# A change to a kernel

A Trainium2 kernel in raw Bass. Each change is traced through the code before it is run; then its result is given, and at the end why.

## The inputs

From the reference program:

~~~python
D_MODEL = 1024
BATCH = 1
SEQ = 512
DEPTH = 2
CHUNK = 64
MEM_LEN = 256
N_A_LAYERS = DEPTH // 2
N_B_LAYERS = DEPTH - N_A_LAYERS
MEM_HEADS = 4
MEM_HEAD_DIM = 64
MEM_W = MEM_HEADS * MEM_HEAD_DIM
MAIN_W = D_MODEL - MEM_W
CONV_W = MAIN_W
CONV_K = 3
DIFF_HEAD_DIM = 64
DIFF_HEADS = MAIN_W // (2 * DIFF_HEAD_DIM)
DIFF_QK = DIFF_HEADS * DIFF_HEAD_DIM
ROPE_DIM = DIFF_HEAD_DIM // 4
ROPE_THETA = 500000.0
D_FF = 4 * D_MODEL
Q_BLOCK = 128
EPS = 1e-6
SUBLN_EPS = 1e-5
DEPTH_2 = 1
D_MIX = D_MODEL
CONV_CH = D_MIX // 2
CONV_GROUPS = 8
CONV_WIDTH = 31
SB_HEADS = 8
SB_HEAD_DIM = 64
SB_WIDTH = SB_HEADS * SB_HEAD_DIM
D_FF_2 = int(math.ceil((8 * D_MODEL / 3) / 256) * 256)
IN_COLS = 2 * CONV_CH + 3 * SB_WIDTH
_drawn_inputs = setup_inputs
def setup_inputs(seed=0):
    out = dict(first_inputs(seed))
    for name, value in second_inputs(seed + 1).items():
        if name != "x":
            out[name + "_2"] = value
    return out
def setup_inputs(seed=0):
    import zlib
    import numpy as np
    out = dict(_drawn_inputs(seed))
    spreads = {}
    factors = {'norm_mlp': 3.811,
     'b_q_norm': 8.0,
     'b_subln': 45.368,
     'kv_norm': 5.144,
     'k_norm': 8.0,
     'mem_norm': 8.0,
     'mem_q_norm': 8.0,
     'mem_k_norm': 8.0,
     'conv_b_2': 22.424,
     'conv_ln_g_2': 117.511,
     'conv_ln_b_2': 200.0,
     'g_pre_mix_2': 8.0,
     'attn_norm_g_2': 64.0,
     'g_post_mix_2': 31.494,
     'g_pre_ffn_2': 24.734,
     'g_post_ffn_2': 34.996}
    for name, (base, spread) in spreads.items():
        noise = np.random.default_rng([zlib.crc32(name.encode()), seed]).standard_normal(out[name].shape)
        drawn = base * np.exp(spread * noise) if base else spread * noise
        out[name] = __import__('jax').numpy.asarray(drawn.astype(out[name].dtype))
    for name, factor in factors.items():
        out[name] = (out[name] * factor).astype(out[name].dtype)
    return out
~~~

## The kernel

This version passes the check below. Parts that the changes do not touch are left out, as marked.

~~~python
import itertools
import math
import numpy as np
import concourse.bass as bass
from concourse import mybir
ALU = mybir.AluOpType
ACT = mybir.ActivationFunctionType
AX = mybir.AxisListType
F32 = mybir.dt.float32
F32R = mybir.dt.float32r
BF16 = mybir.dt.bfloat16
T = 512
D = 1024
# ... lines 14 to 19 left out
NEG = -1e30
# ... lines 21 to 48 left out
def constants():
# ... lines 50 to 54 left out
    chunk = np.where(i[None, :] // 64 <= i[:, None] // 64, 0.0, NEG).astype(np.float32)
# ... lines 56 to 64 left out
    def wait_ge(self, sem, value):
        if value > self.met.get(sem.name, 0):
            self.e.wait_ge(sem, value)
            self.met[sem.name] = value
class Chunk:
    def __init__(self, first, ks, n, tiles, at):
        self.first, self.ks, self.n, self.tiles, self.at = first, ks, n, tiles, at
        self.kts = [len(k) for k in ks]
        self.last = first + len(ks) - 1
def build(nc, cols, ins, out):
    sems = {}
    def S(name):
        if name not in sems:
            sems[name] = nc.alloc_semaphore(f"s_{name}")
        return sems[name]
# ... lines 80 to 92 left out
    banks = [nc.alloc_psum_tensor(f"ps{b}", [128, 512], F32) for b in range(8)]
    X = sb([128, 4, D])
    Ah, Al = sb([128, 8, T], F32R), sb([128, 8, T], F32R)
    a_off, b_off = top[0] - 32768, top[0]
    Bh, Bl = sb([128, 8, T], F32R), sb([128, 8, T], F32R)
# ... lines 98 to 108 left out
    FS = sb([128, 16])
# ... lines 110 to 118 left out
        def take(shape, dt=F32):
            t = place(shape, dt, at[0])
            at[0] += size(shape, dt)
            assert at[0] <= 229344, at[0]
            return t
        take.at = at
        return take
    r_end = 229344 - 4096
    SQ = place([128, D], F32, r_end)
# ... lines 128 to 130 left out
    SL, CH = {}, {}
    n_at = [0]
    def slab(parts, r0, kt, gain=None):
        src, at = [], 0
        for w, c0, n in parts:
            src.append((w[r0:r0 + kt * 128, c0:c0 + n].rearrange("(k p) c -> p k c", p=128), at, n))
            at += n
        slabs.append((src, kt, at, gain, r0 // 128))
        return len(slabs) - 1
    def chunk(parts, ks, tiles=4, gain=None):
        first = len(slabs)
        for k in ks:
            slab(parts, 128 * k[0], len(k), gain)
        c = Chunk(first, ks, sum(p[2] for p in parts), tiles, n_at[0])
        n_at[0] += tiles - 1
        return c
    def by(per, rows=8):
        return [list(range(k, min(k + per, rows))) for k in range(0, rows, per)]
    W = ins
    for l in range(2):
        CH["mem", l] = chunk([(W["w_mem_kv"][l], 0, 512)], by(2), tiles=2)
    CH["qm"] = chunk([(W["a_w_in"][0], 2304, 256)], by(4))
    for j in range(6):
        for c, c0 in enumerate((768, 1536, 0)):
            SL["gate", 3 * j + c] = slab([(W["a_w_in"][0], c0 + j * 128, 128)], 0, 8)
    for l in range(2):
        if l == 0:
            for n in range(2):
                CH["wo", 0, n] = chunk([(W["w_o"][0], 512 * n, 512)], by(2))
        else:
            wq, wkv, wo = W["b_w_q"][0], W["w_kv"], W["w_o"][1]
            CH["qb"] = chunk([(wq, 256, 128), (wq, 640, 384)], by(2), gain="mix1")
            CH["kb"] = chunk([(wkv, 256, 128), (wkv, 640, 128), (wkv, 1280, 256)], by(2), gain="kv")
            CH["qa"] = chunk([(wq, 0, 256), (wq, 384, 256)], by(2), gain="mix1")
            CH["ka"] = chunk([(wkv, 0, 256), (wkv, 384, 256)], by(2), gain="kv")
            CH["va"] = chunk([(wkv, 768, 512)], by(2), gain="kv")
            CH["o1", 0] = chunk([(wo, 0, 512)], [[6, 7], [4, 5]])
            CH["o1", 1] = chunk([(wo, 512, 512)], [[6, 7], [4, 5], [0, 1]])
            CH["o2", 0] = chunk([(wo, 0, 512)], [[0, 1], [2, 3]])
            CH["o2", 1] = chunk([(wo, 512, 512)], [[2, 3]])
        for g in range(4):
            for m in range(8):
                SL["up", l, 8 * g + m] = slab([(W["w_up"][l], (8 * g + m) * 128, 128)], 0, 8)
            for n in range(2):
                CH["down", l, g, n] = chunk([(W["w_down"][l][1024 * g:1024 * g + 1024, :], 512 * n, 512)], by(2))
    w2 = W["w_in_2"][0]
    IN_FIRST = ["g0", "v0", "g3", "v3", "g1", "v1", "g2", "v2", "q0", "k0", "q1", "k1"]
    IN_LATER = ["q2", "k2", "q3", "k3"]
    IN_COL = {"v": 0, "g": 512, "q": 1024, "k": 1536}
    def in_tile(x):
        SL["in", x] = slab([(w2, IN_COL[x[0]] + 128 * int(x[1]), 128)], 0, 8)
    for x in IN_FIRST:
        in_tile(x)
# ... lines 184 to 199 stand in the diff
    def tile_of(c, t):
        return (S("w_used"), c.last + 1) if t == c.tiles - 1 else (S("n_tile"), c.at + t + 1)
    JOB = {n: i for i, n in enumerate(("mem", "mix0", "mlp0", "mix1", "mlp1", "pre_mix", "pre_ffn"))}
    RES = {("wo", 0): 0, ("mlp", 0): 8, ("o1", 0): 40, ("o1", 1): 44, ("o2", 0): 48, ("o2", 1): 52, ("mlp", 1): 56}
    STAT = {n: i for i, n in enumerate(("mem", "mix0", "mlp0", "mix1", "mlp1", "pre_mix", "pre_ffn"))}
    SQN = {n: max(4 * i - 2, 0) for n, i in STAT.items()}
    def x_ready(job, t):
# ... lines 207 to 210 left out
        if job == "pre_ffn":
# ... lines 212 to 220 left out
    def attention_steps(slots, u0, every, after=0):
# ... lines 222 to 229 left out
    PLAN_A = [[] for _ in range(38)]
# ... lines 231 to 352 left out
        for step in [s for slot in plan for s in slot]:
# ... lines 354 to 376 left out
    A.quad, A.after = {}, {}
    for i, a in enumerate(A.head):
        A.quad[a] = i % 2
        A.after[a] = USE[("A",) + list(A.head)[i - 2]] + 1 if i >= 2 else 0
    take = region()
    HSQ = take([128, 12, 64])
    KS = take([128, 2, 2, 256])
# ... lines 384 to 388 left out
    take = region(x_off)
# ... lines 390 to 400 left out
    take = region()
# ... lines 402 to 429 left out
    CC = [(place([128, T], F32R, a_off + 16384 + 4096 * h), place([128, T], F32R, a_off + 18432 + 4096 * h))
# ... lines 431 to 443 left out
    def values_of(g, kb):
        x, h, _ = heads_of(g)
# ... lines 446 to 455 left out
    take = region()
# ... lines 457 to 472 left out
    assert take.at[0] <= r_end, (take.at[0], r_end)
    SPh, SPl, ATh, ATl = (place([128, NC], F32R, b_off + 4 * NC * q) for q in range(4))
    LN_ = place([128, NC], F32, b_off + 16 * NC)
    OSs = [place([128, T], F32, b_off + 20 * NC + 2048 * q) for q in range(2)]
    OQ, TN = SQ[:, 0:512], SQ[:, 512:1024]
    M2h, M2l = Ah, Al
# ... lines 479 to 485 stand in the diff
    assert take.at[0] <= r_end
    def zap(z, c):
        o = 256 * (c == 3)
        return banks[3 * z + min(c, 2)][:, o:o + T - QS0[c]]
    def in_done(x):
        return (S("glu"), GLU.index(int(x[1])) + 1) if x[0] == "v" else (S("in_ev"), EV.index(x) + 1)
    def out_of_7(step):
        kind = step[0]
        if kind == "tile":
            return in_done(step[1])
        if kind == "cv":
            return S("cv_ev"), step[1] + 1
        if kind == "pt":
            return S("pair_n"), step[1] + 1
# ... lines 500 to 505 stand in the diff
            e.dma_start(MEMX[:, t, :], ins["mem"][0, 128 * t:128 * t + 128, :]).then_inc(S(f"memx{t}"), 16)
        for i, (parts, kt, n, _, _) in enumerate(slabs):
            if i == 2:
                for t in range(4):
                    e.dma_start(X[:, t, :], ins["x"][0, 128 * t:128 * t + 128, :]).then_inc(S(f"x{t}"), 16)
            q.wait_ge(S("w_lo"), 2 * (i - N_RAW) + 2)
            dst = RAW[i % N_RAW][:, 0:kt * n].rearrange("p (k c) -> p k c", k=kt)
            for src, c0, c in parts:
                e.dma_start(dst[:, :, c0:c0 + c], src).then_inc(S(f"w_raw{i % N_RAW}"), 16)
        for t in range(4):
            q.wait_ge(S("post_dve"), 5 + t + 1)
            e.dma_start(out[0, 128 * t:128 * t + 128, 0:512], X[:, t, 0:512]).then_inc(S("stored"), 16)
        q.wait_ge(S("stored"), 16 * 8)
    def gpsimd_program(e):
# ... lines 520 to 553 left out
        def rope(buf, t):
# ... lines 555 to 572 left out
            TTT(x2, x2, tr[:, :, 0:8], ALU.add).then_inc(S("roped"), 1)
# ... lines 574 to 583 left out
        for step in PLAN_C:
# ... lines 585 to 588 left out
            elif step[0] == "cv":
                taps = CV_GROUPS[step[1]]
                for part in ([k for k in taps if k < 16], [k for k in taps if k >= 16]):
# ... lines 592 to 594 left out
                    q.wait_ge(S("w_used"), SL["in", "k3"] + 1)
# ... lines 596 to 603 left out
        q.wait_ge(S("values"), 8)
        q.wait_ge(S("mix_lo"), 4)
        q.wait_ge(S("pair_lo"), 4)
        e.dma_start(GP[:, :], ins["g_post_mix_2"].broadcast_to([128, D])).then_inc(S("gp"), 16)
        def post(c):
            for t in range(3):
                q.wait_ge(S("post_v"), 8 * c + 2 * t + 2)
                TTT(X[:, t, 512:1024], TF[:, t, 512:1024], X[:, t, 512:1024], ALU.add).then_inc(S("post_pool"), 1)
        post(0)
        q.wait_ge(S("post_dve"), 5)
        q.wait_ge(S("post_v"), 8)
        e.dma_start(GP[:, :], ins["g_post_ffn_2"].broadcast_to([128, D])).then_inc(S("gp"), 16)
        post(1)
    def tensor_program(e):
# ... lines 618 to 620 left out
        def next_slab():
            i = at["slab"]
            at["slab"] += 1
            q.wait_ge(S("w_lo"), 2 * i + 2)
            return i, WH[i % N_SPLIT], WL[i % N_SPLIT]
        def mm3(ps, lh, ll, rh, rl, start, stop, skip=False):
            k = dict(skip_group_check=True) if skip else {}
            mm(ps, lh, rh, start=start, stop=False, **k)
            mm(ps, lh, rl, start=False, stop=False, **k)
            return mm(ps, ll, rh, start=False, stop=stop, **k)
        def no_step(*a):
            pass
        def tile_t(xh, xl, job, bank, free, turn=no_step, step=no_step):
            i, wh, wl = next_slab()
# ... lines 635 to 645 left out
        def tile_n(c, xh, xl, ready, b0, free, turn=no_step, step=no_step, behind=no_step, done=0):
            n, order = c.n, [k for ks in c.ks for k in ks]
            for j, ks in enumerate(c.ks):
                if j < done:
                    continue
                i, wh, wl = next_slab()
                for t in range(c.tiles):
                    a = slice(t * 128, t * 128 + 128)
                    for r, k in enumerate(ks):
                        turn(j, t, r)
                        ready(k)
                        if k == order[0]:
                            free(t)
                        m = mm3(banks[b0 + t][:, 0:n], xh[:, k, a], xl[:, k, a], wh[:, r * n:r * n + n],
                                wl[:, r * n:r * n + n], k == order[0], k == order[-1])
                    if t == c.tiles - 1:
                        m.then_inc(S("w_used"), 1)
                    elif k == order[-1]:
                        m.then_inc(S("n_tile"), 1)
                    if t % 2 == 1:
                        step(2 * j + t // 2)
                    behind(j, t)
        def turned(job):
            return lambda k: q.wait_ge(S("turn_lo"), 8 * JOB[job] + k + 1)
        def turn(src, job, k, ts, last):
            for t in ts:
                q.wait_ge(*x_ready(job, t))
                i = e.transpose(banks[4 + k % 4][:, 128 * t:128 * t + 128], src[:, t, 128 * k:128 * k + 128], IDENT)
            if last:
                i.then_inc(S("turn_ps"), 1)
        def turn_first(src, job, tiles=4):
            for ts in (range(tiles - 1), (tiles - 1,)):
                for k in range(4):
                    turn(src, job, k, ts, ts[-1] == tiles - 1)
        def turn_next(src, job, k, tiles=4):
# ... lines 681 to 684 left out
        def turn_in_chunk(src, job, tiles=4):
            return lambda j, t, k: (turn_next(src, job, 4 + 2 * t + k, tiles) if j == 0 and 2 * t + k < 4 else None)
        def spread(x, job):
# ... lines 688 to 762 left out
            def step(h):
                for s in A.plan[2 * n + h]:
                    mem_step(A, *s)
# ... lines 766 to 772 left out
        def into_residual(key, xh, xl, ready, base, b0=(4, 0)):
# ... lines 774 to 825 left out
        held = []
        def piece(c, j, t, ks):
            chunk = CH[c]
            if t == 0 and ks[0] == chunk.ks[j][0]:
                held[:] = next_slab()
            _, wh, wl = held
            b = t if c == ("o2", 1) else 4 + t
            out = isinstance(c, tuple)
            for k in ks:
                a = slice(128 * t, 128 * t + 128)
                if not out:
                    q.wait_ge(S("turn_lo"), 8 * JOB["mix1"] + 4 * (k // 4) + t + 1)
                    xh, xl = Ah[:, k, a], Al[:, k, a]
                else:
# ... lines 840 to 843 left out
                    xh, xl = CC[k][0][:, a], CC[k][1][:, a]
                first, last = k == chunk.ks[0][0], k == chunk.ks[-1][-1]
# ... lines 846 to 964 left out
        def v2_slab(j):
            c = CH["v2"]
            _, wh, wl = next_slab()
            for t in range(4):
                if j == 0:
                    q.wait_ge(S("spread"), 2)
# ... lines 971 to 974 left out
                if t == 3:
                    m.then_inc(S("w_used"), 1)
# ... lines 977 to 1014 left out
        def values(u):
# ... lines 1016 to 1024 left out
            i.then_inc(S("values"), 1)
# ... lines 1026 to 1034 left out
        def block_step(kind, *a):
# ... lines 1036 to 1038 left out
            if kind == "tile":
# ... lines 1040 to 1042 left out
                if n == 0:
                    q.wait_ge(S("turn_lo"), 8 * JOB["pre_mix"] + 8)
# ... lines 1045 to 1051 left out
            elif kind == "va":
                values(a[0])
# ... lines 1054 to 1084 left out
                q.wait_ge(S("rs_n"), 3 * USE["ln",] + 3)
                for t in range(4):
                    m = e.transpose(banks[7][:, 128 * t:128 * t + 128], LNR[:, t:t + 1].broadcast_to([128, 128]), IDENT)
                m.then_inc(S("ln_ps"), 1)
        def mixed_ready(k):
            if k < 4:
# ... lines 1091 to 1123 stand in the diff
            for n in range(2 * f):
                tile_t(Ah, Al, "pre_ffn", n % 4, lambda: ffn_free(g, n),
                       turn_in_tile(X, "pre_ffn") if g == 0 and n == 0 else no_step)
# ... lines 1127 to 1139 stand in the diff
        at = {"hi": 0}
        e.dma_start(CON[:, :], ins["con"][:, 0:320]).then_inc(S("con"), 16)
        e.dma_start(COL[:, :], ins["pack"]).then_inc(S("col"), 16)
        e.dma_start(CT[:, :], ins["con"][:, 320:832]).then_inc(S("con2"), 16)
        e.preload_act_table_set("natural_log_exp_and_others")
        def weights(to):
            for i in range(at["hi"], min(to, NSLAB)):
                _, kt, n, gain, k0 = slabs[i]
                for h in range(2):
                    a = slice(h * kt * n // 2, (h + 1) * kt * n // 2)
                    q.wait_ge(S(f"w_raw{i % N_RAW}"), 16 * raw_loads(i))
                    q.wait_ge(S("w_used"), i - N_SPLIT + 1)
                    g = col(gain, k0 + h) if gain else 1.0
                    act(WH[i % N_SPLIT][:, a], RAW[i % N_RAW][:, a], ACT.Copy, scale=g).then_inc(S("w_hi"), 1)
                at["hi"] = i + 1
        def square(src, job, t):
            q.wait_ge(*x_ready(job, t))
            if job == "pre_ffn":
                q.wait_ge(S("post_dve"), min(t + 1 + (t == 3), 5))
            q.wait_ge(S("sq"), SQN[job] + t)
            act(SQ[:, :], src[:, t, :], ACT.Square, accum_out=sums(job)[:, t:t + 1]).then_inc(S("sq"), 1)
        def rsqrt(use, n):
            u = USE[use]
            v, r, g = (SM[:, u % 4, 16 * j:16 * j + n] for j in range(3))
            q.wait_ge(S("rs_v"), u + 1)
            act(r, v, ACT.Ln).then_inc(S("rs_l"), 1)
            q.wait_ge(S("rs_l"), u + 1)
            act(g, r, ACT.Exp, scale=-0.5).then_inc(S("rs_e"), 1)
        def turn(job, dst, gain, k, tiles=4):
            q.wait_ge(S("turn_ps"), 8 * JOB[job] + k + 1)
            q.wait_ge(S("col"), 16)
            act(dst[:, k, 0:128 * tiles], banks[4 + k % 4][:, 0:128 * tiles], ACT.Copy, scale=col(gain, k)).then_inc(
                S("turn_hi"), 1)
        def spread(n):
            q.wait_ge(S("spread_ps"), n + 1)
            act(RB[:, :], banks[7][:, :], ACT.Copy).then_inc(S("spread"), 1)
        def mem_step(m, kind, *a):
            p, step = m.pre, (kind,) + a
            turns = banks[m.tb]
            if kind == "na":
                if a[0] == "k":
                    q.wait_ge(S("ks"), 2 * a[1] + a[2] + 1)
                    src = KS[:, a[1], a[2], :]
                else:
                    q.wait_ge(S("qs"), a[1] + 1)
                    src = m.q(a[1])
                q.wait_ge(S("rs_v"), m.after[a])
                act(m.scratch[m.quad[a]], src.rearrange("p (h d) -> p h d", h=4), ACT.Square).then_inc(S("head_sq"), 1)
            elif kind == "nb":
                rsqrt((m.name,) + a, 4)
            elif kind in ("kt", "qt", "t", "o"):
                q.wait_ge(S(p + "b6"), m.bank6[step] + 1)
                if kind == "kt":
                    l, pr = a
                    act(KMh[l][:, pr, :], turns[:, 0:256], ACT.Copy, scale=col(f"memk{l}")).then_inc(S(p + "b6_hi"), 1)
# ... lines 1195 to 1197 left out
                elif kind == "t":
                    q.wait_ge(S(p + "pv"), a[0])
                    act(m.PH[:, :], turns[:, :], ACT.Copy).then_inc(S(p + "b6_hi"), 1)
                else:
                    act(m.cc(a[0])[0], turns[:, 0:256].rearrange("p (a b) -> p a b", a=2), ACT.Copy).then_inc(
                        S(p + "b6_hi"), 1)
            elif kind == "x":
                u, i, pr = a[0], a[0] // 2, a[0] % 2
                M = m.MX[:, u % 4, :]
# ... lines 1207 to 1209 left out
                for hh in range(2):
                    sc = 0.125 if m.l == 0 else RQ["QB"][:, i, 4 + 2 * pr + hh:5 + 2 * pr + hh]
                    act(m.EX[:, u % 2, 256 * hh:256 * hh + 256], banks[m.lb + hh][:, 0:256], ACT.Exp,
                        bias=M[:, 2 + hh:3 + hh], scale=sc, accum_out=M[:, 4 + hh:5 + hh]).then_inc(S(p + "exp"), 1)
# ... lines 1214 to 1221 left out
        for l in range(2):
# ... lines 1223 to 1231 left out
            for t in range(2):
                q.wait_ge(*tile_of(c, t))
                q.wait_ge(S("rs_n"), 3 * USE["mem"] + 3)
                r = rms("mem", t, 1)
                act(KS[:, l, t, :], banks[2 * l + t][:, 0:256], ACT.Copy, scale=r).then_inc(S("ks"), 1)
                act(VMh[l][:, t, :], banks[2 * l + t][:, 256:512], ACT.Copy, scale=r).then_inc(S("mem_v_hi"), 1)
# ... lines 1238 to 1242 left out
        for t in range(4):
            q.wait_ge(*tile_of(c, t))
            q.wait_ge(S("rs_n"), 3 * USE["mix0"] + 3)
            act(QS[:, t, :], banks[t][:, 0:256], ACT.Copy, scale=rms("mix0", t, 1)).then_inc(S("qs"), 1)
        spread(0)
        def gate_hi(j):
            q.wait_ge(S("gate_out"), j + 1)
            q.wait_ge(S("w_used"), CH["mem", 1].last + 1)
            act(Bh[:, j, :], G[:, j % 2, :], ACT.Copy).then_inc(S("gate_hi"), 1)
# ... lines 1252 to 1304 left out
        def unit_step(kind, *a):
# ... lines 1306 to 1371 left out
            elif kind == "X":
                u, i = a[0], a[0] % 4
                nk = 128 * (i + 1)
                M = B.MX[:, u % 4, :]
# ... lines 1376 to 1380 left out
                for w, E in ((0, E1[:, u % 3, 0:nk]), (1, E2[:, u % 2, 0:nk])):
                    b, c0 = logits_at(i, w)
                    act(E, banks[b][:, c0:c0 + nk], ACT.Exp, bias=M[:, 2 + w:3 + w], scale=r[:, w:w + 1],
                        accum_out=M[:, 4 + w:5 + w]).then_inc(S("df_exp"), 1)
            elif kind == "O":
# ... lines 1386 to 1391 left out
                act(OQ1[:, :], OS[:, :], ACT.Square).then_inc(S("sub_sq"), 1)
            elif kind == "R":
                rsqrt(("sub",) + a, 4)
            elif kind == "C":
# ... lines 1396 to 1399 left out
                act(CC[HEADS[g]][0][:, :], OT[:, :], ACT.Copy).then_inc(S("sub_hi"), 1)
# ... lines 1401 to 1424 left out
        act(CWH[:, :], COL[:, cols["convw"] + 3:cols["convw"] + 124:4], ACT.Copy).then_inc(S("cw"), 1)
        def block_step(kind, *a):
# ... lines 1427 to 1438 left out
            elif kind == "lo" and a[0] == "v3":
                q.wait_ge(*in_done("v3"))
                act(GLH[:, :], GL[:, 3, :], ACT.Copy).then_inc(S("cv_h"), 1)
            elif kind == "lo" and a[0] in QK:
# ... lines 1443 to 1445 left out
                act((QZh if x[0] == "q" else KZh)[:, p, :], QKS[:, i % 2, :], ACT.Copy).then_inc(S("qk_hi"), 1)
            elif kind == "v2_out":
                for t in range(4):
                    q.wait_ge(*tile_of(CH["v2"], t))
                    act(VZh[:, t, :], banks[4 + t][:, :], ACT.Copy, scale=rms("pre_mix", t, 1)).then_inc(S("vz_hi"), 1)
# ... lines 1451 to 1461 left out
            elif kind == "sl":
# ... lines 1463 to 1465 left out
                act(SPh[:, :], LN_[:, :], ACT.Copy).then_inc(S("sp_hi"), 1)
# ... lines 1467 to 1473 left out
            elif kind == "ah":
                u = a[0]
                q.wait_ge(S("sb_exp"), 3 * u + 3)
                q.wait_ge(S("values"), u)
                act(ATh[:, :], TT[:, :], ACT.Copy).then_inc(S("at_hi"), 1)
            elif kind == "kp":
                u = a[0]
                r = slice(64 * (u % 2), 64 * (u % 2) + 64)
                q.wait_ge(S("values"), u + 1)
                q.wait_ge(S("pair_n"), u // 2 - 1)
                act(OSs[u // 2 % 2][r, :], banks[6][r, :], ACT.Copy).then_inc(S("keep"), 1)
                if u % 2:
                    q.wait_ge(S("keep"), u + 1)
                    q.wait_ge(S("pair_ps"), u // 2)
                    act(OQ, OSs[u // 2 % 2][:, :], ACT.Square).then_inc(S("pair_sq"), 1)
# ... lines 1489 to 1491 left out
            elif kind == "pr":
                rsqrt(("pair",) + a, 8)
                q.wait_ge(S("rs_n"), 3 * USE["pair", a[0]] + 3)
                q.wait_ge(S("pair_lo"), a[0])
                act(TN.rearrange("p (a b) -> p a b", a=8), HST[:, 0:8].unsqueeze(2).broadcast_to([128, 8, 64]),
                    ACT.Copy).then_inc(S("pair_b"), 1)
            elif kind == "pl":
                p = a[0]
                q.wait_ge(S("pair_n"), p + 1)
                q.wait_ge(S("w_used"), SL["in", "k3"] + 1)
                act(M2h[:, 4 + p, :], TN, ACT.Copy).then_inc(S("pair_hi"), 1)
            elif kind == "ln_sub":
                q.wait_ge(S("tap"), len(TAPS))
                q.wait_ge(S("cv_g"), 1)
                for j in range(4):
                    q.wait_ge(S("ln_dve"), j + 1)
                    act(GL[:, j, 0:T], CV[:, j, :], ACT.Square).then_inc(S("ln_act"), 1)
            elif kind == "ln_rs":
                rsqrt(("ln",), 4)
            elif kind == "silu":
                j = a[0]
                q.wait_ge(S("ln_dve"), j + 5)
                act(CV[:, j, :], CV[:, j, :], ACT.Silu, bias=col("lnb", j), scale=col("lng", j)).then_inc(S("ln_act"), 1)
                q.wait_ge(S("ln_act"), j + 5)
                q.wait_ge(S("cv_used"), len(CV_GROUPS))
                act(M2h[:, j, :], CV[:, j, :], ACT.Copy).then_inc(S("mix_hi"), 1)
                if j == 3:
# ... lines 1519 to 1548 stand in the diff
            turn("pre_ffn", Ah, "pre_ffn", k)
        for t in range(2, 4):
            square(X, "pre_ffn", t)
        weights(SL["gt", 0] + 2)
        for k in range(4, 8):
            turn("pre_ffn", Ah, "pre_ffn", k)
# ... lines 1555 to 1561 stand in the diff
                weights(SL["gt", m] + 3)
                if m == 0:
                    spread(2)
                if m > F0[g]:
                    h2_hi(g, m - 1)
                q.wait_ge(S("gate2"), 2 * m + 1)
                act(T5[:, m % 2, :], T5[:, m % 2, :], ACT.Silu).then_inc(S("silu"), 1)
                weights(SL["u2", m] + 3)
# ... lines 1570 to 1587 stand in the diff
            else:
                q.wait_ge(S("post_dve"), 10)
            e.dma_start(out[0, 128 * t:128 * t + 128, 512:1024], X[:, t, 512:1024]).then_inc(S("stored"), 16)
    def vector_program(e):
        q = Lane(e)
        tt, ts, stt = e.tensor_tensor, e.tensor_scalar, e.scalar_tensor_tensor
        at = {"lo": 0}
        def weights(to):
            for i in range(at["lo"], min(to, NSLAB)):
                _, kt, n, gain, k0 = slabs[i]
                for h in range(2):
                    a = slice(h * kt * n // 2, (h + 1) * kt * n // 2)
                    q.wait_ge(S("w_hi"), 2 * i + h + 1)
                    lo, raw, hi = WL[i % N_SPLIT][:, a], RAW[i % N_RAW][:, a], WH[i % N_SPLIT][:, a].bitcast(F32)
                    if gain:
                        stt(lo, raw, col(gain, k0 + h), hi, ALU.mult, ALU.subtract).then_inc(S("w_lo"), 1)
                    else:
                        tt(lo, raw, hi, ALU.subtract).then_inc(S("w_lo"), 1)
                at["lo"] = i + 1
        def rsqrt_a(use, src, n, scale, eps):
            u = USE[use]
            q.wait_ge(S("rs_n"), 3 * (u - 4) + 3)
            ts(SM[:, u % 4, 0:n], src, scale, eps, ALU.mult, ALU.add).then_inc(S("rs_v"), 1)
        def rsqrt_b(use, dst, n):
# ... lines 1612 to 1614 left out
            tt(r, g, g, ALU.mult).then_inc(S("rs_n"), 1)
            q.wait_ge(S("rs_n"), 3 * u + 1)
            stt(r, r, -0.5, v, ALU.mult, ALU.mult).then_inc(S("rs_n"), 1)
            q.wait_ge(S("rs_n"), 3 * u + 2)
            stt(dst, r, 1.5, g, ALU.add, ALU.mult).then_inc(S("rs_n"), 1)
        def stats(job, n=4):
            q.wait_ge(S("sq"), SQN[job] + n)
            rsqrt_a(job, sums(job, n), n, 1.0 / D, EPS)
            rsqrt_b(job, rms(job, 0, n), n)
        def turn(job, hi, lo, gain, k, tiles=4):
            q.wait_ge(S("turn_hi"), 8 * JOB[job] + k + 1)
            n = 128 * tiles
            stt(lo[:, k, 0:n], banks[4 + k % 4][:, 0:n], col(gain, k), hi[:, k, 0:n].bitcast(F32), ALU.mult,
                ALU.subtract).then_inc(S("turn_lo"), 1)
        def mem_step(m, kind, *a):
            p, step = m.pre, (kind,) + a
            turns = banks[m.tb]
            if kind in ("na", "nb"):
# ... lines 1633 to 1635 left out
                if kind == "na":
                    q.wait_ge(S("head_sq"), h + 1)
                    e.tensor_reduce(st[:, 4:8], m.scratch[z], AX.X, ALU.add).then_inc(S("head_sum"), 1)
                    q.wait_ge(S("head_sum"), h + 1)
                    rsqrt_a((m.name,) + a, st[:, 4:8], 4, 1.0 / 64, EPS)
                else:
# ... lines 1642 to 1644 left out
                    tt(v, v, st[:, 0:4].unsqueeze(2).broadcast_to([128, 4, 64]), ALU.mult).then_inc(S("head"), 1)
            elif kind in ("kt", "qt", "t", "o"):
# ... lines 1647 to 1655 left out
                elif kind == "t":
                    tt(m.PL[:, :], turns[:, :], m.PH[:, :].bitcast(F32), ALU.subtract).then_inc(S(p + "b6_lo"), 1)
                else:
                    h, lo = m.cc(a[0])
                    tt(lo, turns[:, 0:256].rearrange("p (a b) -> p a b", a=2), h.bitcast(F32), ALU.subtract).then_inc(
                        S(p + "b6_lo"), 1)
            elif kind == "s":
                u, i, pr = a[0], a[0] // 2, a[0] % 2
                M = m.MX[:, u % 4, :]
                q.wait_ge(S(p + "out"), u - 3)
                for hh in range(2):
                    q.wait_ge(S(p + "logits"), 2 * u + hh + 1)
                    e.tensor_reduce(M[:, hh:hh + 1], banks[m.lb + hh][:, 0:256], AX.X, ALU.max).then_inc(S(p + "max"), 1)
                q.wait_ge(S(p + "max"), 3 * u + 2)
                if m.l == 0:
                    ts(M[:, 2:4], M[:, 0:2], -0.125, None, ALU.mult).then_inc(S(p + "max"), 1)
                else:
                    q.wait_ge(S("rs_n"), 3 * USE["B", "QB", i] + 3)
                    stt(M[:, 2:4], M[:, 0:2], -1.0, RQ["QB"][:, i, 4 + 2 * pr:6 + 2 * pr], ALU.mult, ALU.mult).then_inc(
                        S(p + "max"), 1)
            elif kind == "x":
                u = a[0]
                M = m.MX[:, u % 4, :]
                q.wait_ge(S(p + "exp"), 2 * u + 2)
                e.reciprocal(M[:, 6:8], M[:, 4:6]).then_inc(S(p + "recip"), 1)
            elif kind == "v":
                u, i, pr = a[0], a[0] // 2, a[0] % 2
                M = m.MX[:, u % 4, :]
# ... lines 1684 to 1822 left out
        def unit_step(kind, *a):
# ... lines 1824 to 1873 left out
            elif kind == "D":
                u, i = a[0], a[0] % 4
                nk = 128 * (i + 1)
                M = B.MX[:, u % 4, :]
# ... lines 1878 to 1886 left out
                x, _, _ = heads_of(u // 4)
# ... lines 1888 to 1890 left out
            elif kind == "X":
                u = a[0]
                M = B.MX[:, u % 4, :]
# ... lines 1894 to 1959 left out
        tt(CWL[:, :], COL[:, cols["convw"] + 3:cols["convw"] + 124:4], CWH[:, :].bitcast(F32), ALU.subtract).then_inc(
            S("cw"), 1)
        done = 0
        def taps(n):
            nonlocal done
            for i in range(done, min(done + n, len(TAPS))):
                j, k = TAPS[i]
                done = i + 1
                q.wait_ge(S("glu"), GLU.index(j) + 1)
                q.wait_ge(S("tap"), i)
                if k == 0:
                    ts(CV[:, j, :], GL[:, j, 0:T], col("convw", j), col("convb", j), ALU.mult, ALU.add).then_inc(
                        S("tap"), 1)
                else:
                    stt(CV[:, j, :], GL[:, j, k:k + T], col("convw", 4 * k + j), CV[:, j, :], ALU.mult, ALU.add).then_inc(
                        S("tap"), 1)
        def tile_out(x):
            ps = banks[IN_FIRST.index(x) % 4 if x in IN_FIRST else 7][:, :]
            q.wait_ge(S("w_used"), SL["in", x] + 1)
            q.wait_ge(S("spread"), 2)
            if x[0] == "g":
# ... lines 1981 to 1983 left out
                tt(T4[:, j % 2, :], ps, RB[:, :], ALU.mult).then_inc(S("in_ev"), 1)
            elif x[0] == "v":
# ... lines 1986 to 1988 left out
                tt(GL[:, int(x[1]), 30:30 + T], ps, T4[:, j % 2, :], ALU.mult).then_inc(S("glu"), 1)
            else:
                i = QK.index(x)
                q.wait_ge(S("qk_lo"), i - 1)
                stt(QKS[:, i % 2, :], ps, 0.125 if x[0] == "q" else 1.0, RB[:, :], ALU.mult, ALU.mult).then_inc(
                    S("in_ev"), 1)
        def block_step(kind, *a):
# ... lines 1996 to 2001 left out
            elif kind == "lo" and a[0] == "v3":
                q.wait_ge(S("cv_h"), 1)
                tt(GLL[:, :], GL[:, 3, :], GLH[:, :].bitcast(F32), ALU.subtract).then_inc(S("cv_g"), 1)
            elif kind == "lo" and a[0] in QK:
# ... lines 2006 to 2009 left out
                tt(lo[:, p, :], QKS[:, i % 2, :], hi[:, p, :].bitcast(F32), ALU.subtract).then_inc(S("qk_lo"), 1)
# ... lines 2011 to 2015 left out
            elif kind == "sp":
                u = a[0]
                q.wait_ge(S("sb_l"), u + 1)
                for b in range(3):
                    o = slice(ZOF[b], ZOF[b] + ZN[b])
                    stt(LN_[:, o], banks[3 * (u % 2) + b][:, 0:ZN[b]], 0.0, LN_[:, o], ALU.max, ALU.add).then_inc(S("sp"), 1)
            elif kind == "sl":
                u = a[0]
                q.wait_ge(S("sp_hi"), u + 1)
                tt(SPl[:, :], LN_[:, :], SPh[:, :].bitcast(F32), ALU.subtract).then_inc(S("sp_lo"), 1)
            elif kind == "at":
                u = a[0]
                q.wait_ge(S("at_hi"), u + 1)
                tt(ATl[:, :], TT[:, :], ATh[:, :].bitcast(F32), ALU.subtract).then_inc(S("at_lo"), 1)
            elif kind == "co" and a[0] > 0:
                q.wait_ge(S("cv_used"), a[0] + 1)
                q.wait_ge(S("cv_ev"), a[0])
                tt(CV[:, 3, :], banks[7][:, :], CV[:, 3, :], ALU.add).then_inc(S("cv_ev"), 1)
# ... lines 2034 to 2039 left out
            elif kind == "pt":
                p = a[0]
                q.wait_ge(S("pair_t"), p + 1)
                q.wait_ge(S("pair_lo"), p)
                stt(TN, banks[7][:, :], col("attng", p), OSs[p % 2][:, :], ALU.mult, ALU.mult).then_inc(S("pair_n"), 1)
            elif kind == "pl":
                p = a[0]
                q.wait_ge(S("pair_hi"), p + 1)
                tt(M2l[:, 4 + p, :], TN, M2h[:, 4 + p, :].bitcast(F32), ALU.subtract).then_inc(S("pair_lo"), 1)
            elif kind == "ln_sub":
                q.wait_ge(S("ln_ps"), 1)
                for j in range(4):
                    stt(CV[:, j, :], banks[7][:, :], -1.0 / 512, CV[:, j, :], ALU.mult, ALU.add).then_inc(S("ln_dve"), 1)
# ... lines 2053 to 2057 left out
            elif kind == "ln_mul":
                q.wait_ge(S("ln_ps"), 3)
                for j in range(4):
                    tt(CV[:, j, :], banks[7][:, :], CV[:, j, :], ALU.mult).then_inc(S("ln_dve"), 1)
            elif kind == "ll":
                j = a[0]
                q.wait_ge(S("mix_hi"), j + 1)
# ... lines 2065 to 2075 stand in the diff
                tt(a, a, rms2("pre_ffn", t, 1), ALU.mult).then_inc(S("post_s"), 1)
                q.wait_ge(S("post_s"), 4 + 3 * t + 2)
            rsqrt_a(("post", c, t), a, 1, 1.0 / D, EPS)
            rsqrt_b(("post", c, t), b, 1)
            q.wait_ge(S("rs_n"), 3 * USE["post", c, t] + 3)
            if c == 1:
                tt(b, b, rms("pre_ffn", t, 1), ALU.mult).then_inc(S("post_s"), 1)
                q.wait_ge(S("post_s"), 4 + 3 * t + 3)
            q.wait_ge(S("gp"), 16 * c + 16)
            for h in range(2):
# ... lines 2086 to 2102 stand in the diff
        for k in range(4, 8):
            turn("pre_ffn", Ah, Al, "pre_ffn", k)
        stats("pre_ffn")
        q.wait_ge(S("rs_n"), 3 * USE["pre_ffn"] + 3)
        tt(rms2("pre_ffn"), rms("pre_ffn"), rms("pre_ffn"), ALU.mult).then_inc(S("rms2"), 1)
        def h2_lo(g, m):
            q.wait_ge(S("h2_hi"), m + 1)
            tt(Bl[:, m - F0[g], :], T6[:, m % 2, :], Bh[:, m - F0[g], :].bitcast(F32), ALU.subtract).then_inc(
                S("h2_lo"), 1)
        for g, f in enumerate(FG):
            for m in range(F0[g], F0[g] + f):
                z = m % 2
                weights(SL["gt", m] + 3)
                n = 2 * (m - F0[g])
                q.wait_ge(S("spread"), 3)
                q.wait_ge(S("w_used"), SL["gt", m] + 1)
                q.wait_ge(S("gate2"), 2 * m - 2)
                tt(T5[:, z, :], banks[n % 4][:, :], RB[:, :], ALU.mult).then_inc(S("gate2"), 1)
                if m > F0[g]:
                    h2_lo(g, m - 1)
                weights(SL["u2", m] + 3)
                q.wait_ge(S("w_used"), SL["u2", m] + 1)
                q.wait_ge(S("silu"), m + 1)
# ... lines 2126 to 2145 stand in the diff
        block.scalar(scalar_program)
        block.gpsimd(gpsimd_program)
        block.sync(sync_program)
_W = ["w_kv", "a_w_in", "b_w_q", "w_mem_kv", "w_o", "w_up", "w_down", "w_in_2", "w_out_2", "w_gate_2", "w_up_2",
      "w_down_2", "x", "mem", "b_q_norm", "k_norm", "b_lam", "g_post_mix_2", "g_post_ffn_2"]
def kernel(**inputs):
# ... lines 2152 to 2158 left out
    ins = {n: nc.dram_tensor(f"in_{n}", a.shape, mybir.dt.from_np(a.dtype), kind="ExternalInput").ap()
           for n, a in host.items()}
    out = nc.dram_tensor("out_0", (1, T, D), F32, kind="ExternalOutput").ap()
# ... lines 2162 to 2164 left out
~~~

## The check

Each version is built for the chip and then run in the instruction-level simulator with its race detector on. The run must end, and the outputs must be finite and agree with the reference within bounds. A version can fail by a data race, a semaphore race, a deadlock, NaN or inf, wrong values, a read of memory that it has not written, or a refusal by the build. The simulator fills memory that was never written with NaN and refuses most reads of bytes that still belong to an earlier tile. The race detector takes semaphore waits and drains, with what follows from them, as order. Queue order serves between TensorE's matmuls and transposes, except in the row-tile case below; on another engine it does not order a compute instruction's write after an earlier compute instruction's read, whatever the distance. It also counts as data races, when nothing orders them, two engines on one PSUM bank and 32-partition quadrant, reads included; two matmuls from different row tiles of one tiling mode into one bank and quadrant; and two Pool instructions in which different Q7 cores both read or both write the same 16 partitions, the cores being counted from each operand's start partition. A wait on an engine's compute instruction covers its earlier compute instructions. Most reads of SBUF or PSUM bytes last written under another tensor's name are refused, padding included.

## Change 1, to the kernel above

~~~diff
--- before.py
+++ after.py
@@ -184,16 +184,21 @@
     CH["v2"] = chunk([(w2, 2048, 512)], by(2))
     for x in IN_LATER:
         in_tile(x)
-    for n in range(2):
-        CH["out", n] = chunk([(W["w_out_2"][0], 512 * n, 512)], [[4, 5], [6, 7], [0, 1], [2, 3]])
+    OUT_KS = [[4, 5], [6, 7], [0, 1], [2, 3]]
+    for n, j in [(n, j) for n in range(2) for j in range(3)] + [(0, 3), (1, 3)]:
+        SL["out", n, j] = slab([(W["w_out_2"][0], 512 * n, 512)], 128 * OUT_KS[j][0], 2)
     FG = (8, 8, 6)
     F0 = (0, 8, 16)
     for g, f in enumerate(FG):
         for m in range(F0[g], F0[g] + f):
             SL["gt", m] = slab([(W["w_gate_2"][0], m * 128, 128)], 0, 8)
             SL["u2", m] = slab([(W["w_up_2"][0], m * 128, 128)], 0, 8)
-        for n in range(2):
-            CH["down2", g, n] = chunk([(W["w_down_2"][0][F0[g] * 128:(F0[g] + f) * 128, :], 512 * n, 512)], by(2, f))
+        w = W["w_down_2"][0][F0[g] * 128:(F0[g] + f) * 128, :]
+        if g < 2:
+            CH["down2", g, 0] = chunk([(w, 0, 512)], by(2, f))
+        DN = [(1, j) for j in range(f // 2)] if g < 2 else [(0, 0), (0, 1), (1, 0), (1, 1), (0, 2), (1, 2)]
+        for n, j in DN:
+            SL["down2", g, n, j] = slab([(w, 512 * n, 512)], 256 * j, 2)
     NSLAB = len(slabs)
     def raw_loads(i):
         return sum(len(slabs[j][0]) for j in range(i % N_RAW, i + 1, N_RAW))
@@ -479,7 +484,7 @@
     DH, DL = place([128, 16, 128], F32R, a_off), place([128, 16, 128], F32R, a_off + 16384)
     LNR = HST[:, 16:20]
     take = region()
-    F = take([128, 4, D])
+    F = take([128, 4, 512])
     GP = take([128, D])
     T5, T6 = take([128, 2, T]), take([128, 2, T])
     TF = take([128, 4, D])
@@ -500,6 +505,10 @@
         if kind == "ln_var":
             return S("rs_v"), USE["ln",] + 1
         return S("ln_dve"), 4 if kind == "ln_sub" else 8
+    def strip_done(name, n, t):
+        if t == 3:
+            return S("w_used"), (SL["out", n, 3] if name == "out" else SL["down2", 2, n, 2]) + 1
+        return S("o_tile" if name == "out" else "d_tile"), 2 * t + n + 1
     def sync_program(e):
         q = Lane(e)
         for t in range(2):
@@ -1091,33 +1100,51 @@
                 q.wait_ge(S("mix_lo"), k + 1)
             else:
                 q.wait_ge(S("pair_lo"), k - 3)
+        def strip(w, ks, t, b, xh, xl, ready, first, last):
+            _, wh, wl = w
+            a = slice(128 * t, 128 * t + 128)
+            for r, k in enumerate(ks):
+                ready(k)
+                c = slice(512 * r, 512 * r + 512)
+                m = mm3(banks[b][:, :], xh[:, k, a], xl[:, k, a], wh[:, c], wl[:, c], first and r == 0,
+                        last and r == len(ks) - 1)
+            return m
+        def out_strip(w, j, n, t):
+            return strip(w, OUT_KS[j], t, 4 * n + t, M2h, M2l, mixed_ready, j == 0, j == 3)
         def out_first(tiles):
             if not held:
                 held[:] = next_slab()
-            c, (_, wh, wl) = CH["out", 0], held
             for t in tiles:
                 q.wait_ge(S("sb_exp"), 21 if t < 3 else 24)
-                for r, k in enumerate(c.ks[0]):
-                    mixed_ready(k)
-                    a = slice(128 * t, 128 * t + 128)
-                    m = mm3(banks[t][:, :], M2h[:, k, a], M2l[:, k, a], wh[:, 512 * r:512 * r + 512],
-                            wl[:, 512 * r:512 * r + 512], r == 0, False)
+                m = out_strip(held, 0, 0, t)
                 if t == 3:
                     m.then_inc(S("w_used"), 1)
+        def last_strips(step, done):
+            w = [next_slab(), next_slab()]
+            for t in range(4):
+                for n in range(2):
+                    m = step(w[n], n, t)
+                    m.then_inc(S("w_used") if t == 3 else S(done), 1)
         held.clear()
         for step in PLAN_C:
             block_step(*step)
         q.wait_ge(S("pair_n"), 4)
-        tile_n(CH["out", 0], M2h, M2l, mixed_ready, 0, lambda t: None, done=1)
         q.wait_ge(S("keep"), 8)
-        tile_n(CH["out", 1], M2h, M2l, mixed_ready, 4, lambda t: None)
-        q.wait_ge(S("f_ev"), 8)
-        turn_first(X, "pre_ffn")
+        for n, j in ((0, 1), (0, 2), (1, 0), (1, 1), (1, 2)):
+            w = next_slab()
+            for t in range(4):
+                m = out_strip(w, j, n, t)
+            m.then_inc(S("w_used"), 1)
+        last_strips(lambda w, n, t: out_strip(w, 3, n, t), "o_tile")
+        for k, ts in ((0, (0, 1, 2)), (1, (0, 1, 2)), (2, (0, 1, 2)), (0, (3,)), (1, (3,)), (2, (3,)), (3, (0, 1, 2, 3))):
+            if k == 3:
+                q.wait_ge(S("post_v"), 8)
+            turn(X, "pre_ffn", k, ts, ts[-1] == 3)
         def ffn_free(g, n):
-            if n < 4 and g < 2:
-                q.wait_ge(S("f_ev"), 8 * g + 4 + n + 1)
+            if n < 4 and g == 0:
+                q.wait_ge(S("post_v"), 2 * n + 1)
             elif n < 4:
-                q.wait_ge(S("f_sum"), 4 + n + 1)
+                q.wait_ge(S("f_ev" if g == 1 else "f_sum"), n + 1)
             else:
                 q.wait_ge(S("gate2"), 2 * F0[g] + n - 3)
         for g, f in enumerate(FG):
@@ -1127,13 +1154,26 @@
                 if g == 0 and n == 0:
                     q.wait_ge(S("turn_lo"), 8 * JOB["pre_ffn"] + 8)
                     spread(X, "pre_ffn")
-            for n in range(2):
-                def down_free(t):
-                    if n == 1:
-                        q.wait_ge(S("f_ev" if g == 0 else "f_sum"), 8 + t + 1 if g == 0 else 8 * (g - 1) + t + 1)
-                    else:
-                        q.wait_ge(S("gate2"), 2 * (F0[g] + f) - 4 + t + 1)
-                tile_n(CH["down2", g, n], Bh, Bl, lambda k: q.wait_ge(S("h2_lo"), F0[g] + k + 1), 0, down_free)
+            def h2_ready(k):
+                q.wait_ge(S("h2_lo"), F0[g] + k + 1)
+            def down_free(t):
+                q.wait_ge(S("gate2"), 2 * (F0[g] + f) - 4 + t + 1)
+            def down_strip(w, j, n, t):
+                if n == 0 and j == 0:
+                    down_free(t)
+                return strip(w, (2 * j, 2 * j + 1), t, 4 * n + t, Bh, Bl, h2_ready, j == 0 and (n == 0 or g == 0),
+                             j == 2 and g == 2)
+            if g < 2:
+                tile_n(CH["down2", g, 0], Bh, Bl, h2_ready, 0, down_free)
+            if g == 0:
+                q.wait_ge(S("turn_lo"), 8 * JOB["pre_ffn"] + 8)
+                q.wait_ge(S("spread"), 3)
+            for n, j in ((1, 0), (1, 1), (1, 2), (1, 3)) if g < 2 else ((0, 0), (0, 1), (1, 0), (1, 1)):
+                w = next_slab()
+                for t in range(4):
+                    m = down_strip(w, j, n, t)
+                m.then_inc(S("w_used"), 1)
+        last_strips(lambda w, n, t: down_strip(w, 2, n, t), "d_tile")
     def scalar_program(e):
         q = Lane(e)
         act = e.activation
@@ -1519,30 +1559,17 @@
                     e.preload_act_table_set("natural_log_exp_and_others")
         for step in PLAN_C:
             block_step(*step)
-        weights(CH["out", 0].first + 3)
-        def f_square(c, n, t):
-            q.wait_ge(S("f_ev" if c == 0 else "f_sum"), 4 * n + t + 1 if c == 0 else 8 + 4 * n + t + 1)
-            if c == 0 and n == 0 and t == 0:
-                q.wait_ge(S("pair_lo"), 4)
-            q.wait_ge(S("f_sq"), 8 * c + 4 * n + t)
-            act(SQ[:, 0:512], F[:, t, 512 * n:512 * n + 512], ACT.Square,
-                accum_out=FS[:, 2 * t + n:2 * t + n + 1]).then_inc(S("f_sq"), 1)
-        def f_copy(c, n, t, b0=0):
-            q.wait_ge(*tile_of(c, t))
-            act(F[:, t, 512 * n:512 * n + 512], banks[b0 + t][:, :], ACT.Copy).then_inc(S("f_ev"), 1)
-        for n in range(2):
-            c = CH["out", n]
-            for j in range(4):
-                weights(c.first + j + 3)
-            for t in range(4):
-                if n == 0 and t == 0:
-                    q.wait_ge(S("values"), 8)
-                    q.wait_ge(S("mix_lo"), 4)
-                    q.wait_ge(S("pair_lo"), 4)
-                f_copy(c, n, t, 4 * n)
-                f_square(0, n, t)
-                if n == 1:
-                    rsqrt(("post", 0, t), 1)
+        def f_square(c, n, t, src):
+            q.wait_ge(S("f_sq"), 8 * c + 2 * t + n)
+            act(SQ[:, 0:512], src, ACT.Square, accum_out=FS[:, 2 * t + n:2 * t + n + 1]).then_inc(S("f_sq"), 1)
+        for i in range(6):
+            weights(SL["out", 0, 0] + i + 3)
+        q.wait_ge(S("pair_lo"), 4)
+        for t in range(4):
+            for n in range(2):
+                q.wait_ge(*strip_done("out", n, t))
+                f_square(0, n, t, banks[4 * n + t][:, :])
+            rsqrt(("post", 0, t), 1)
         for t in range(2):
             square(X, "pre_ffn", t)
         for k in range(4):
@@ -1555,7 +1582,7 @@
         rsqrt("pre_ffn", 4)
         def h2_hi(g, m):
             q.wait_ge(S("gate2"), 2 * m + 2)
-            q.wait_ge(S("w_used"), (CH["down2", g - 1, 1] if g else CH["out", 1]).last + 1)
+            q.wait_ge(S("w_used"), SL["gt", F0[g]])
             act(Bh[:, m - F0[g], :], T6[:, m % 2, :], ACT.Copy).then_inc(S("h2_hi"), 1)
         for g, f in enumerate(FG):
             for m in range(F0[g], F0[g] + f):
@@ -1570,18 +1597,22 @@
             h2_hi(g, F0[g] + f - 1)
             if g == 2:
                 e.preload_act_table_set("natural_log_exp_and_others")
-            for n in range(2):
-                c = CH["down2", g, n]
-                for j in range(len(c.kts)):
+            if g < 2:
+                c = CH["down2", g, 0]
+                for j in range(4):
                     weights(c.first + j + 3)
-                for t in range(4):
-                    if g == 0:
-                        q.wait_ge(S("post_v"), 2 * t + 2)
-                        f_copy(c, n, t)
-                    if g == 2:
-                        f_square(1, n, t)
-                        if n == 1:
-                            rsqrt(("post", 1, t), 1)
+                if g == 0:
+                    for t in range(4):
+                        q.wait_ge(*tile_of(c, t))
+                        act(F[:, t, :], banks[t][:, :], ACT.Copy).then_inc(S("f_ev"), 1)
+                for j in range(4):
+                    weights(c.last + 1 + j + 3)
+        for t in range(4):
+            q.wait_ge(S("f_sum"), 4 + t + 1)
+            f_square(1, 0, t, F[:, t, :])
+            q.wait_ge(*strip_done("down2", 1, t))
+            f_square(1, 1, t, banks[4 + t][:, :])
+            rsqrt(("post", 1, t), 1)
         for t in range(4):
             if t < 3:
                 q.wait_ge(S("post_pool"), 3 + t + 1)
@@ -2065,11 +2096,12 @@
                 tt(M2l[:, j, :], CV[:, j, :], M2h[:, j, :].bitcast(F32), ALU.subtract).then_inc(S("mix_lo"), 1)
         for step in PLAN_C:
             block_step(*step)
-        weights(CH["out", 0].first + 3)
+        for i in range(6):
+            weights(SL["out", 0, 0] + i + 3)
         def post(c, t):
             a = FS[:, 2 * t:2 * t + 1]
             b = FS[:, 8 + t:9 + t]
-            q.wait_ge(S("f_sq"), 8 * c + 4 + t + 1)
+            q.wait_ge(S("f_sq"), 8 * c + 2 * t + 2)
             tt(a, a, FS[:, 2 * t + 1:2 * t + 2], ALU.add).then_inc(S("post_s"), 1)
             q.wait_ge(S("post_s"), 4 * c + (t if c == 0 else 3 * t) + 1)
             if c == 1:
@@ -2086,17 +2118,13 @@
                 o = slice(512 * h, 512 * h + 512)
                 if c == 1:
                     q.wait_ge(S("post_pool"), min(t + 1, 3))
-                stt(TF[:, t, o], F[:, t, o], b, GP[:, o], ALU.mult, ALU.mult).then_inc(S("post_v"), 1)
+                src = F[:, t, :] if c == 1 and h == 0 else banks[4 * h + t][:, :]
+                stt(TF[:, t, o], src, b, GP[:, o], ALU.mult, ALU.mult).then_inc(S("post_v"), 1)
                 if h == 0 or t == 3:
                     q.wait_ge(S("post_v"), 8 * c + 2 * t + h + 1)
                     tt(X[:, t, o], TF[:, t, o], X[:, t, o], ALU.add).then_inc(S("post_dve"), 1)
-        for n in range(2):
-            c = CH["out", n]
-            for j in range(4):
-                weights(c.first + j + 3)
-            if n == 1:
-                for t in range(4):
-                    post(0, t)
+        for t in range(4):
+            post(0, t)
         for k in range(4):
             turn("pre_ffn", Ah, Al, "pre_ffn", k)
         weights(SL["gt", 0] + 2)
@@ -2126,20 +2154,24 @@
                 q.wait_ge(S("h2_lo"), m - 1)
                 tt(T6[:, z, :], banks[(n + 1) % 4][:, :], T5[:, z, :], ALU.mult).then_inc(S("gate2"), 1)
             h2_lo(g, F0[g] + f - 1)
-            for n in range(2):
-                c = CH["down2", g, n]
-                for j in range(len(c.kts)):
+            if g < 2:
+                c = CH["down2", g, 0]
+                for j in range(4):
                     weights(c.first + j + 3)
-                if g == 0:
-                    continue
-                for t in range(4):
-                    o = F[:, t, 512 * n:512 * n + 512]
-                    q.wait_ge(*tile_of(c, t))
-                    q.wait_ge(S("f_ev"), 8 + 4 * n + t + 1)
-                    q.wait_ge(S("f_sum"), 8 * (g - 2) + 4 * n + t + 1)
-                    tt(o, banks[t][:, :], o, ALU.add).then_inc(S("f_sum"), 1)
-                    if g == 2 and n == 1:
-                        post(1, t)
+                if g == 1:
+                    for t in range(4):
+                        q.wait_ge(*tile_of(c, t))
+                        q.wait_ge(S("f_ev"), t + 1)
+                        tt(F[:, t, :], banks[t][:, :], F[:, t, :], ALU.add).then_inc(S("f_sum"), 1)
+                for j in range(4):
+                    weights(c.last + 1 + j + 3)
+            else:
+                weights(NSLAB)
+        for t in range(4):
+            q.wait_ge(*strip_done("down2", 0, t))
+            q.wait_ge(S("f_sum"), t + 1)
+            tt(F[:, t, :], banks[t][:, :], F[:, t, :], ALU.add).then_inc(S("f_sum"), 1)
+            post(1, t)
     with nc.Block() as block:
         block.tensor(tensor_program)
         block.vector(vector_program)
~~~

### Trace

1. The hunks, in order.
- Slab table: `CH["out", n]` becomes eight slabs `SL["out", n, j]` in the order (0,0),(0,1),(0,2),(1,0),(1,1),(1,2),(0,3),(1,3). `CH["down2", g, 0]` stays for g<2, and the rest become `SL["down2", g, n, j]`.
- `F` shrinks to [128, 4, 512], so GP, T5, T6 and TF move down 8192 bytes.
- `strip_done` adds semaphores `o_tile` and `d_tile`.
- Tensor: `strip`, `out_strip`, `last_strips`, new turn order, new `ffn_free`, and down strips with n=1 held in banks 4..7 over all groups.
- Scalar: `f_square` takes a source, squares come from PSUM, the weights calls change, and so does the `h2_hi` wait.
- Vector: the weights calls, `post` reading banks directly, and `f_sum` in four-step counts.

2. Moved buffers. GP now lies at 8192..12288 of the region, inside the old F. Do older tenants still use those bytes? The GP load follows `values` 8, `mix_lo` 4 and `pair_lo` 4, the same three waits the old first F write had. TF is written only after `wait_ge(S("gp"), 16 * c + 16)`, which carries them. The left-out tenant lines cannot be read, but no guard was lost. The total shrinks.

3. Out projection, call the first slab B. `out_first` uses B. The loop (0,1),(0,2),(1,0),(1,1),(1,2) uses B+1..B+5, and `last_strips` takes B+6 (n=0) and B+7 (n=1). This matches the slab order. Banks are 4n+t, with start at j=0 and stop at j=3. Banks 6 and 7 are free after `keep` 8 and `pair_n` 4, waited before the loop. For t<3 `o_tile` counts 2t+n+1. For t=3 `w_used` reaches B+7, then B+8, which equals `SL["out", n, 3] + 1`. The counts agree.

4. Weights for this phase. Scalar runs `weights(B + i + 3)` for i = 0..5, to B+8 exclusive, so all eight slabs are made. Slab B+7 needs `w_used` ≥ B+8-N_SPLIT. N_SPLIT is not printed, but even at 2 that is B+6, which the first six slabs supply. Vector has the same six calls. No stall here.

5. PSUM readers. Scalar squares banks t and 4+t after `strip_done`. Vector reads them after `f_sq` 2t+2, so the two engines' reads of one bank are ordered. Is SQ overwritten unsafely by `square(X, "pre_ffn", 0)`? Scalar's `rsqrt(("post", 0, 3), 1)` waits `rs_v`, which vector raises after `f_sq` 8, so this closes. The `stt` has one PSUM tensor, one SBUF tensor and a pointer scalar; the Trainium skill's PSUM page allows at most one PSUM tensor input.

6. Turn banks. Transposes for k=0..2 with tiles 0,1,2 write banks 4, 5, 6. The body of `x_ready` for `pre_ffn` is left out. Its use after `post` suggests that tile 2 follows `post_v` 6, since Pool's `post_pool` waits `2 * t + 2`. Bank 7 waits `post_v` 8. `turn_ps` rises in the order k=0,1,2,3. Gate tile n<4 in group 0 waits `post_v` 2n+1, the read of bank n.

7. Group 0 and 1 down. `tile_n` fills banks 0..3 and scalar copies them to F (`f_ev` 1..4). Group 1 gates wait `f_ev` n+1. Vector adds group 1 (`f_sum` 1..4), and group 2 gates wait `f_sum` n+1. Banks 4..7 start only at g=0, j=0. Later matmuls into them have start false, and gates use `n % 4`, so nothing clears their bits. The wait on `spread` 3 frees bank 7 first. The n_tile counts follow `n_at`, which now skips the removed chunks. Correct.

8. `h2_hi` now waits `SL["gt", F0[g]]`, the number of slabs before that group's first gate: for g=0 it is B+8, the old value. For g=1 it is reached when the four (1,j) slabs are used. This closes.

9. Weights after group 0, with L = `c.last`. Scalar makes slabs below `c.first + 6` = L+3 inclusive before the F copies, then `weights(L + 1 + j + 3)` to L+6 inclusive. The (1,j) slabs are L+1..L+4 and the next gate pair is L+5 and L+6. Complete, and vector matches. Group 1 is the same.

10. Group 2, with U = `SL["u2", 21]`. The down slabs are the six entries of `DN`: U+1..U+6, so NSLAB = U+7. Who makes the high halves? In scalar's m loop the last call is `weights(SL["u2", m] + 3)` with m=21, upper bound U+3 exclusive, so slabs through U+2. After the loop scalar does `h2_hi(2, 21)`, then `preload_act_table_set`, then reaches `if g < 2:`, which is false. Is there an else? The hunk is contiguous: after that block comes `for t in range(4): q.wait_ge(S("f_sum"), 4 + t + 1)`. The old loop's `for j in range(len(c.kts)): weights(c.first + j + 3)`, which ran for g=2, is removed, and nothing replaces it in scalar.

11. Does any later scalar line call `weights`? The rest is `f_square`, `rsqrt` and the output DMAs. None call it. So slabs U+3..U+6, that is (1,0),(1,1),(0,2),(1,2), never get a `w_hi` increment.

12. Follow it. Vector's group 2 branch is `else: weights(NSLAB)`. It makes low halves through U+2, then for i=U+3 executes `q.wait_ge(S("w_hi"), 2 * i + h + 1)` = 2U+7. Scalar has raised `w_hi` only to 2(U+3) = 2U+6. Vector stops. Tensor uses U+1 and U+2, the n=0 slabs with j=0 and 1, then `next_slab()` for U+3 waits `w_lo` 2U+8 while only 2U+6 exists. Scalar waits `f_sum` 5, which vector would raise after its stuck call. No other engine raises `w_hi`. Sync's raw loads gate on `w_lo` and stall too if slabs remain beyond its ring; its final `post_dve` waits never complete.

13. Remaining places: `strip_done("down2", n, t)` counts `d_tile` 2t+n+1 and ends on U+6 and U+7, consistent. The final F add has `f_sum` 4+t+1 and `f_sq` 8+2t+2, also consistent. They are never reached.

14. Weighing. The riskiest reuse elsewhere, GP inside the old F, has its guards. No earlier race shows in the printed lines. The missing scalar weights for the last four slabs stop vector, tensor and scalar on every schedule. The expected result is a hang in the last FFN group.

Verdict before the run: it deadlocks (chance of passing: 3 in 100).

### Result

The version deadlocked.

~~~text
DeadlockException: Deadlock detected!
simulate(): machine quiescent with 51 timeline(s) still parked — deadlock:
  core 0 I-13066: parked on SemWait { wait: SyncWait { sync_type: semaphore, id: 189, ant_name: Some("s_w_hi"), wait_mode: sem_ge_imm, wait_value: Some(565), wait_reg: None }, receive_overhead_ns: 7 }
  core 0 I-15804: parked on SemWait { wait: SyncWait { sync_type: semaphore, id: 181, ant_name: Some("s_f_sum"), wait_mode: sem_ge_imm, wait_value: Some(5), wait_reg: None }, receive_overhead_ns: 4 }
  core 0 I-16262: parked on SemWait { wait: SyncWait { sync_type: semaphore, id: 177, ant_name: Some("s_post_v"), wait_mode: sem_ge_imm, wait_value: Some(10), wait_reg: None }, receive_overhead_ns: 35 }
[cut]
~~~

## Trying a fix

Steps 10 to 12 found it. `s_w_hi` 565 is vector's 2U+7 with U = 279, the first half of slab 282; `s_f_sum` 5 is scalar's wait, `s_post_v` 10 Pool's. The message is cut afterwards. Scalar must supply U+3..U+6 before its final squares.

~~~diff
--- before.py
+++ after.py
@@ -1608,4 +1608,6 @@
                 for j in range(4):
                     weights(c.last + 1 + j + 3)
+            else:
+                weights(NSLAB)
         for t in range(4):
             q.wait_ge(S("f_sum"), 4 + t + 1)
~~~

The added branch raises `w_hi` to 2 * NSLAB = 572, which covers vector's waits. It follows `h2_hi(2, 21)`, so Tensor can use the early down slabs and raise `w_used` for slot reuse; no wait on `f_sum` stands in between. The remaining risk is a race the hang hid, in the moved `GP` over left-out tenants or in the final reads of banks 4 to 7. The printed guards make a pass likely. Chance of passing: 85 in 100.

The patched version passed the check.

The run confirms that the missing `w_hi` increments were the only fault the check found; the patched version was not run on a chip. The patch cures it: scalar now makes the slabs vector's `weights(NSLAB)` waits for. It gives up no part of the change, and no other place needs mending. The moved `GP` and the reads of banks 4 to 7 passed only together with the rest; what the trace says of left-out tenants was a guess.

## Why change 1 failed

The rule comes from the code and the message: a wait needs a value that some increment reaches, so scalar's last bound on slabs must reach at least as far as vector's. Before the change the loop `for j in range(len(c.kts))` ran for every group in both programs and kept the bounds level. The Trainium skill's page on hangs lists unsatisfiable semaphore waits as a cause, so a chip would hang too (not run).

The trace in hindsight. Steps 10 to 12 decided it, and what they say of scalar's missing slabs held.

Step 9 is false in "slabs below `c.first + 6` = L+3 inclusive": `c.first` is L-3, so the bound L+3 is exclusive and slabs run through L+2. Its later bound, L+6 inclusive, is right, so its conclusion stands.

Step 6 rested on the left-out body of `x_ready`, and steps 2 and 4 touched unprinted region tenants and N_SPLIT. The deadlock alone does not settle these. The patched version keeps those lines and passed, which supports them in the simulator only. The trace named no second fault, and the run showed none.

To carry over. When a change reorders slabs that two engines prepare in step, compute each engine's `weights` bound at the end of every group, check that it covers the slabs Tensor must use before either engine can go on, and compare the last bound of both with NSLAB. Where a loop becomes conditional on the group, check who now makes the slabs of the excluded group.
